# A change to a kernel

A Trainium2 kernel in raw Bass. Each change is traced through the code before it is run; then its result is given, and at the end why.

## The inputs

From the reference program:

~~~python
D_MODEL = 1024
BATCH = 1
SEQ = 1024
DEPTH = 1
DEC_BATCH = 8
DEC_SEQ = 4
PAST_LEN = 8192
PAGE_SIZE = 128
CONV_WIDTH = D_MODEL
CONV_K = 3
GDN_HEADS = 8
GDN_DK = 128
GDN_DV = 128
GDN_CONV_K = 4
GDN_CHUNK = 64
GDN_QK = GDN_HEADS * GDN_DK
GDN_V = GDN_HEADS * GDN_DV
GDN_CONV_CH = 2 * GDN_QK + GDN_V
MEM_TOKENS = 256
MEM_HEADS = 4
MEM_HEAD_DIM = D_MODEL // MEM_HEADS
MEM_Q = MEM_HEADS * MEM_HEAD_DIM
PEER_HEADS = 8
PEER_N_KEYS = 128
PEER_N_EXPERTS = PEER_N_KEYS * PEER_N_KEYS
PEER_D_KEY = 256
PEER_D_HALF = PEER_D_KEY // 2
PEER_TOPK = 16
PEER_BLOCK = 256
N_BRANCHES = 3
EPS = 1e-6
SPLITS = (CONV_WIDTH, CONV_WIDTH, CONV_WIDTH,
          GDN_QK, GDN_QK, GDN_V, GDN_V, GDN_HEADS, GDN_HEADS,
          MEM_Q, N_BRANCHES * D_MODEL)
IN_COLS = 3 * CONV_WIDTH + 2 * GDN_QK + 2 * GDN_V + 2 * GDN_HEADS + MEM_Q + N_BRANCHES * D_MODEL
kernel_name = 'hybrid_conv_gdn_mem_peer_step'
~~~

The reference program's inputs, by name, type and shape:

~~~text
x_prompt: float32 [1, 1024, 1024]
x_sample: float32 [8, 4, 1024]
mem_prompt: float32 [1, 256, 1024]
cache_mem_k: float32 [1, 8, 256, 4, 256]
cache_mem_v: float32 [1, 8, 256, 4, 256]
state_conv: float32 [1, 8, 2, 1024]
state_gdn_conv: float32 [1, 8, 3, 3072]
state_gdn: float32 [1, 8, 8, 128, 128]
norm_mix_g: float32 [1, 1024]
w_in: float32 [1, 1024, 11280]
conv_w: float32 [1, 3, 1024]
gdn_conv_w: float32 [1, 4, 3072]
gdn_a_log: float32 [1, 8]
gdn_dt_bias: float32 [1, 8]
gdn_norm_g: float32 [1, 128]
mem_norm_g: float32 [1, 1024]
w_mem_kv: float32 [1, 1024, 2048]
w_br_conv: float32 [1, 1024, 1024]
w_br_gdn: float32 [1, 1024, 1024]
w_br_mem: float32 [1, 1024, 1024]
w_out: float32 [1, 1024, 1024]
norm_ffn_g: float32 [1, 1024]
peer_w_q: float32 [1, 1024, 2048]
peer_sub_keys: float32 [1, 2, 8, 128, 128]
peer_u: float32 [1, 16384, 1024]
peer_v: float32 [1, 16384, 1024]
final_norm_g: float32 [1024]
~~~

## The kernel

This version passes the check below. Parts that the changes do not touch are left out, as marked.

~~~python
import math
from contextlib import ExitStack
import concourse.bass as bass
from concourse import mybir
P = 128
F32 = mybir.dt.float32
F32R = mybir.dt.float32r
I32 = mybir.dt.int32
U32 = mybir.dt.uint32
ALU = mybir.AluOpType
ACT = mybir.ActivationFunctionType
X = mybir.AxisListType.X
ds = bass.ds
D = 1024
KT = D // P
TP = 1024
NB, TS = 8, 4
NS = NB * TS
N = TP + NS
NCH = 3
CH = N // NCH
NT = 9
CK, GK = 3, 4
H = 8
M = 256
# ... lines 26 to 41 left out
def chunk(c):
    return slice(c * CH, (c + 1) * CH)
class Weights:
    def __init__(self, nc, ctx, name, slots_of=None, side=None):
        def sem(n):
            return nc.alloc_semaphore(f"{name}_{n}")
        if slots_of:
            self.raw, self.high, self.low = slots_of.raw, slots_of.high, slots_of.low
        else:
            self.allocate(nc, ctx, name, side)
        self.landed = [sem("landed0"), sem("landed1")]
        self.high_made = sem("high_made")
        self.low_made = sem("low_made")
        self.product_done = sem("product_done")
        self.passed = sem("passed")
    def allocate(self, nc, ctx, name, side):
        self.raw = ctx.enter_context(nc.sbuf_tensor(name + "_raw", [P, 2, KT, P], F32, side=side))
        self.high = [ctx.enter_context(nc.sbuf_tensor(f"{name}_high{s}", [P, KT, P], F32R, side=side)) for s in range(2)]
        self.low = [ctx.enter_context(nc.sbuf_tensor(f"{name}_low{s}", [P, KT, P], F32R, side=side)) for s in range(2)]
def load_weights(sp, wt, dram, column, w, s, first=False):
# ... lines 62 to 66 left out
def cut_weights(pool, wt, s, turn, w, first=False):
    pool.wait_ge(wt.landed[s], 16 * turn + 16)
    if not first:
        pool.wait_ge(wt.product_done, w - 1)
        pass_waits(pool, wt.passed)
    pool.tensor_copy(wt.high[s][:, :, :], wt.raw[:, s, :, :]).then_inc(wt.high_made, 1)
    pool.wait_ge(wt.high_made, w + 1)
    pool.tensor_tensor(wt.low[s][:, :, :], wt.raw[:, s, :, :], wt.high[s][:, :, :].bitcast(F32),
                       ALU.subtract).then_inc(wt.low_made, 1)
def multiply(pe, wt, high, low, banks, s, rows=P, cut=None, each=None):
    for n in range(NCH):
        for kk in range(KT):
            if cut and n == 0:
                pe.wait_ge(cut[0], cut[1] + kk + 1)
            if each:
                pe.wait_ge(each, KT * n + kk + 1)
            for a, b in ((wt.high[s], high), (wt.high[s], low), (wt.low[s], high)):
                last = pe.matmul(banks[0:rows, n, 0:CH], a[:, kk, 0:rows], b[:, kk, chunk(n)],
                                 start=(kk == 0 and a is wt.high[s] and b is high),
# ... lines 86 to 91 stand in the diff
    def did(self, instruction):
        instruction.then_inc(self.sem, 1)
# ... lines 94 to 102 left out
RING = 6
K_LAG = 2
def start_up(nc, k, io, tmp, xT, high, low, wt, w_ab, w_ab_high, w_ab_low, kT, v_rows, mem_flat):
# ... lines 106 to 112 left out
    with ExitStack() as ctx:
        def sb(name, shape):
            return ctx.enter_context(nc.sbuf_tensor("su_" + name, shape, F32))
# ... lines 116 to 130 left out
        landed = [sem(f"landed{s}") for s in range(RING)]
# ... lines 132 to 136 left out
        mem_normed, normed, high_made, low_made = sem("mem_normed"), sem("normed"), sem("high_made"), sem("low_made")
        product_done, kv_kept, kv_turned, rows_kept, kv_out = (
            sem("product_done"), sem("kv_kept"), sem("kv_turned"), sem("rows_kept"), sem("kv_out"))
# ... lines 140 to 226 left out
        def _(pe):
# ... lines 228 to 234 left out
            def turn(kind, t):
                arrive(kind, t)
                size = P if kind == "mem" else x_size[t]
                for half in range(2):
                    q = 2 * t + half + (0 if kind == "mem" else 2 * MT)
                    bank_free(q)
                    for c in range(4):
                        at = (4 * half + c) * P
                        last = pe.transpose(ps_t[:, q % 3, c * P:c * P + size], slot(kind, t)[0:size, at:at + P],
                                            k["ident"][0:size, 0:size])
                    last.then_inc(turned, 1)
# ... lines 246 to 398 left out
        def _(dve):
# ... lines 400 to 428 left out
            for q in range(2 * MT):
                dve.wait_ge(turned, q + 1)
                t, half = q // 2, q % 2
# ... lines 432 to 477 left out
def project_in(nc, k, io, tmp, high, low, wt, w_ab_high, w_ab_low):
# ... lines 479 to 485 left out
    with ExitStack() as ctx:
        def sb(name, shape, dt=F32):
            return ctx.enter_context(nc.sbuf_tensor(name, shape, dt))
        def sem(name):
            return nc.alloc_semaphore(name)
        ps = ctx.enter_context(nc.psum_tensor("p_in", [P, 2, 4, 512], F32))
# ... lines 492 to 536 left out
        def _(pe):
# ... lines 538 to 561 left out
            def turn_states(q):
                g, half = q // 2, q % 2
# ... lines 564 to 628 left out
        def _(dve):
# ... lines 630 to 713 left out
            for q in range(8):
                g, half = q // 2, q % 2
# ... lines 716 to 718 left out
                at = (max(g - 1, 0) * KT + 4 * half) * P
                dve.tensor_copy(dst[:, at:at + 512], ps[0:rows, q % 2, 3, :]).then_inc(states_kept, 1)
SCALE = (D // MH) ** -0.5
def load_cache(sp, io, cache, cache_in, name, b):
    sp.dma_start(cache[:, b, :, :], io[name][b].rearrange("(t p) h d -> p t (h d)", p=P)).then_inc(cache_in[b], 16)
def load_queries(sp, tmp, q, q_in, t):
    sp.dma_start(q[:, t % 2, :, :], tmp["mq"][:, :, t * P:(t + 1) * P]).then_inc(q_in[t % 2], 16)
class Programs:
    def __init__(self, sync, sync_end, gpsimd, tensor, value_sums, tensor_end, scalar, vector, vector_end, soft, stored, s_summed, s_out_kept):
        self.sync, self.sync_end, self.gpsimd, self.tensor, self.value_sums, self.tensor_end = sync, sync_end, gpsimd, tensor, value_sums, tensor_end
        self.scalar, self.vector, self.vector_end = scalar, vector, vector_end
        self.soft, self.stored, self.s_summed, self.s_out_kept = soft, stored, s_summed, s_out_kept
def attend(nc, k, io, tmp, kT, v_rows, q, qs, q_in, qs_in, banks, cache, rest):
    tiles = TP // P
    R = MH * TS
    with ExitStack() as ctx:
        def sb(name, shape, dt=F32):
            return ctx.enter_context(nc.sbuf_tensor("at_" + name, shape, dt))
        def sem(name):
            return nc.alloc_semaphore("at_" + name)
        probs = sb("probs", [P, 2, MH, M])
# ... lines 740 to 743 left out
        keysT = sb("keysT", [P, 2, KT, M])
        s_probs = sb("s_probs", [P, M])
# ... lines 746 to 753 left out
        rows_kept, rows_turned = sem("rows_kept"), sem("rows_turned")
        zeroed, padded, s_turned, s_kept_dve, s_kept_act, s_scored, s_summed, s_out_kept, s_stored, soft = (
            sem(n) for n in ("zeroed", "padded", "s_turned", "s_kept_dve", "s_kept_act", "s_scored", "s_summed",
                             "s_out_kept", "s_stored", "soft"))
        def scores_of(t):
            return banks[:, 2 * (t % 2):2 * (t % 2) + 2, :].rearrange("p b (h m) -> p (b h) m", m=M)
        probs_turned = banks[:, 4:6, :].rearrange("p b (c n) -> p (b c) n", n=P)
        values_of = banks[:, 6:8, :].rearrange("p b (c n) -> p (b c) n", n=P)
        s_scores = banks[:, 4, 0:M]
        def s_values(half):
            return banks[:, 4 * half + 3, :]
        def s_columns(c):
            return banks[:, 4 * (c // 4) + 3, (c % 4) * P:(c % 4 + 1) * P]
        def keys_bank(g):
            return banks[:, g % 4, :].rearrange("p (c n) -> p c n", n=P)
        def keys_half(g):
            return keysT[:, (g // 4) % 2, 4 * (g % 2):4 * (g % 2) + 4, (g // 2 % 2) * P:(g // 2 % 2 + 1) * P]
        def sync(sp):
            for b in range(2):
                load_cache(sp, io, cache, cache_in, "cache_mem_k", b)
# ... lines 774 to 799 left out
        def tensor(pe):
# ... lines 801 to 809 left out
            def turn(t):
                pe.wait_ge(normed, t + 1)
                if t:
                    pe.wait_ge(kept, t)
                for b in range(MH * MT):
                    last = pe.transpose(probs_turned[:, b, :], probs[:, t % 2, b // MT, (b % MT) * P:(b % MT + 1) * P], k["ident"][:, :])
                last.then_inc(turned, 1)
# ... lines 817 to 970 left out
HG = H // 2
# ... lines 972 to 976 left out
def gates_and_samples(nc, k, io, tmp, high, low, wt, w0, q, qs, q_in, qs_in):
    tiles = 3 * KT
    chunks = tiles * NCH
# ... lines 980 to 983 left out
    with ExitStack() as ctx:
        def sb(name, shape, dt=F32):
            return ctx.enter_context(nc.sbuf_tensor("gs_" + name, shape, dt))
# ... lines 987 to 991 left out
        upto, after = sb("upto", [NS, NS]), sb("after", [NS, NS])
# ... lines 993 to 1010 left out
        ps = ctx.enter_context(nc.psum_tensor("gs_ps", [P, 4, 512], F32))
# ... lines 1012 to 1022 left out
        o_copied, o_part, intra_done, o_made, o_squared, o_rooted, o_inverted, o_normed, o_turned, y_made = (
# ... lines 1024 to 1029 left out
        def wide(b, rows=slice(0, NS)):
# ... lines 1031 to 1092 left out
        def _(pe):
# ... lines 1094 to 1110 left out
            def turn(out, src, n):
                for h in range(HS):
                    last = pe.transpose(out[:, h, :], src[:, h, :], k["ident"][0:n, 0:n])
                return last
# ... lines 1115 to 1275 left out
        def _(dve):
            dve.tensor_tensor(upto[:, :], k["upto"][0:NS, 0:NS], k["same_seq"][:, :], ALU.mult).then_inc(cut, 1)
            dve.tensor_tensor(after[:, :], k["after"][0:NS, 0:NS], k["same_seq"][:, :], ALU.mult).then_inc(cut, 1)
# ... lines 1279 to 1293 left out
            def half(hf):
# ... lines 1295 to 1347 left out
                dve.scalar_tensor_tensor(out=y[:, :, :], in0=small(3, 0, P), scalar=k["gdn_gain"][:, 0:1], in1=of(z, hf),
                                         op0=ALU.mult, op1=ALU.mult).then_inc(y_made, 1)
# ... lines 1350 to 1362 left out
def delta_prompt(nc, k, io, tmp, first, first_in, wt, at, banks8, dead):
    chunks = TP // P
    NL = len(LEVELS)
    HALF = P // 2
# ... lines 1367 to 1369 left out
    with ExitStack() as ctx:
        def sb(name, columns=P):
            return [ctx.enter_context(nc.sbuf_tensor(f"dp_{name}{g}", [P, HG, columns], F32)) for g in range(2)]
        def over_dead(n, name):
            return [nc.alloc_sbuf_tensor_at(f"dp_{name}{g}", [P, HG, P], F32, offset=dead + (2 * n + g) * 4 * HG * P) for g in range(2)]
        def one(name, shape):
            return ctx.enter_context(nc.sbuf_tensor("dp_" + name, shape, F32))
# ... lines 1377 to 1384 left out
        upto_q = one("upto_q", [P, P])
        steps = one("steps", [P, P])
        decays_q = one("decays_q", [P, NT, H])
# ... lines 1388 to 1390 left out
        R = sb("R", HALF)
        v_in = sb("v_in")
        k_out, read, v_new, o_state, o, o_sq = (
            over_dead(n, name) for n, name in enumerate(("k_out", "read", "v_new", "o_state", "o", "o_sq")))
        logs, norms = one("logs", [P, 2, H]), one("norms", [P, 2, H])
        k_length, k_power = one("k_length", [P, H]), one("k_power", [P, H])
        g_step, beta_in = one("g_step", [P, H]), one("beta_in", [P, H])
        read_by, out_by, state_by, o_by = (one(n, [P, 2, H]) for n in ("read_by", "out_by", "state_by", "o_by"))
        o_ss, o_log, o_inv, o_r = (one(n, [P, H]) for n in ("o_ss", "o_log", "o_inv", "o_r"))
        banks = banks8[:, :, :].rearrange("p (g b) (h n) -> p g b h n", g=2, h=HG)
        landed = [sem("landed0"), sem("landed1")]
        z_landed = [sem("z_landed0"), sem("z_landed1")]
        stored = [sem("stored0"), sem("stored1")]
        names = ("totalled exp_made masked zeroed upto_made steps_made decays_made squared summed logged o_logged "
                 "norms_made o_inverted shifted g_stepped g_ready scaled o_scaled diffed raised beta_weighed weighted gram attn_done attn_kept "
                 "L_ready hot_made inv_made invT_made r_done r_kept grown invT_ready inv_kept "
                 "back_turned back_kept krow_done krow_kept vrow_done vrow_kept read_done read_kept v_ready v_done v_kept state_done "
                 "intra_done grow_done S_part S_ready o_part o_ready o_squared o_normed o_turned y_ready S_out").split()
        m = {n: sem(n) for n in names}
        block = ctx.enter_context(nc.Block())
        def q_of(g, s):
            return qkv[:, s, 0, g * HG:(g + 1) * HG, :]
        def k_of(g, s):
            return qkv[:, s, 1, g * HG:(g + 1) * HG, :]
        def v_of(g, s):
            return qkv[:, s, 2, g * HG:(g + 1) * HG, :]
        def S_of(g):
            return S[:, g * HG:(g + 1) * HG, :]
        def of_group(x, g):
            return x[:, g * HG:(g + 1) * HG]
        def odd_columns(x, lv):
            return x[:, :, :].rearrange("p h (c e j) -> p h c e j", e=2, j=LEVELS[lv])[:, :, :, 1, :]
        def packed(x, lv):
            return x.rearrange("p h (c j) -> p h c j", j=LEVELS[lv])
        def level_at(t, lv, g, per):
            return (t * per + lv) * 2 + g + 1
        def B(g, b):
            return banks[:, g, b, :, :]
        def R_bank(g):
            return banks[:, g, 3, :, 0:HALF]
        def grow_bank(g):
            return banks[:, g, 3, :, HALF:P]
        wide_sums = [banks[:, a, 1, :, :].rearrange("p h n -> p (h n)").rearrange("p (h n) -> p h n", n=HALF) for a in range(2)]
        shifts = banks[:, 1, 1, 0, 0:H]
        @block.sync
        def _(sp):
            def load(t, s):
                sp.dma_start(qkv[:, s, :, :, :], tmp["qkv"][:, :, ds(t * P, P)].rearrange("p (a h) n -> p a h n", h=H)).then_inc(landed[s], 16)
            def load_z(t, s):
                sp.dma_start(z[:, s, :, :], tmp["z"][:, :, ds(t * P, P)]).then_inc(z_landed[s], 16)
            def store(t):
                for g in range(2):
                    sp.wait_ge(m["y_ready"], 2 * t + g + 1)
                    sp.dma_start(tmp["yb"][:, g * HG:(g + 1) * HG, ds(t * P, P)], y[:, g, :, :]).then_inc(stored[g], 16)
            def turn(t, s):
                sp.wait_ge(m["state_done"], 2 * t + 2)
                load(t + 2, s)
                store(t)
                load_z(t + 2, s)
# ... lines 1450 to 1474 left out
        def _(pe):
# ... lines 1476 to 1479 left out
            def turn(out, src):
                for h in range(HG):
                    last = pe.transpose(out[:, h, :], src[:, h, :], k["ident"][:, :])
                return last
# ... lines 1484 to 1505 left out
            def multiply_keys(t, g, s):
                heads(B(g, 0), k_of(g, s), k_of(g, s)).then_inc(m["gram"], 1)
            def multiply_queries(t, g, s):
                heads(B(g, 1), k_of(g, s), q_of(g, s)).then_inc(m["attn_done"], 1)
# ... lines 1510 to 1519 left out
                heads(grow_bank(g), inv[g], R[g]).then_inc(m["grown"], 1)
            def turn_back(t, g):
# ... lines 1522 to 1530 stand in the diff
                    pe.wait_ge(m["L_ready"], n + 1)
                    if not first:
                        pe.wait_ge(m["S_ready"], n - 1)
                    heads(B(g, 0), k_of(g, s), S_of(g)).then_inc(m["read_done"], 1)
# ... lines 1535 to 1565 left out
                for g in range(2):
# ... lines 1567 to 1572 left out
                    heads(B(g, 1), q_of(g, s), S_of(g)).then_inc(m["state_done"], 1)
# ... lines 1574 to 1577 left out
                for g in range(2):
                    n = 2 * t + g
                    pe.wait_ge(m["v_kept"], n + 1)
                    heads(B(g, 3), k_out[g], v_new[g]).then_inc(m["grow_done"], 1)
                    if not first:
                        pe.wait_ge(m["y_ready"], n - 1)
                    elif not last:
                        pe.wait_ge(m["raised"], n + 3)
                    heads(B(g, 2), attnT[g], v_new[g]).then_inc(m["intra_done"], 1)
                if not last:
                    for g in range(2):
                        pe.wait_ge(m["o_part"], 2 * t + g + 1)
                        multiply_queries(t + 1, g, 1 - s)
            at.tensor(pe)
            totals = banks[:, 0, 0, :, :].rearrange("p h n -> p (h n)")[:, 0:3 * NT * H].rearrange("p (a c) -> p a c", a=3)
            for n, mask in enumerate(("upto", "after", "ones")):
                last = pe.matmul(totals[:, n, :], k[mask][:, :], k["glog"][:, :, :], start=True, stop=True)
            last.then_inc(m["totalled"], 1)
            for b in range(3):
                at.value_sums(pe, b)
            for g in range(2):
# ... lines 1599 to 1617 left out
            chunk_turn(1, 1)
            with pe.Fori(1, chunks // 2 - 1) as i:
                for s in range(2):
# ... lines 1621 to 1629 stand in the diff
                act.activation(sq_q[g][:, :, :], q_of(g, s), ACT.Square)
                act.activation(sq_k[g][:, :, :], k_of(g, s), ACT.Square).then_inc(m["squared"], 1)
            def square_output(t, g, s):
                act.wait_ge(m["o_ready"], 2 * t + g + 1)
                for h in range(HG):
                    at = g * HG + h
# ... lines 1636 to 1675 left out
            def chunk_turn(t, s, next_landed, first=False, last=False, second=False):
# ... lines 1677 to 1696 left out
                for g in range(2):
                    act.wait_ge(m["back_turned"], 2 * t + g + 1)
                    act.copy(inv[g][:, :, :], B(g, 0)).then_inc(m["back_kept"], 1)
                for g in range(2):
                    n = 2 * t + g
                    act.wait_ge(m["v_done"], n + 1)
                    act.copy(v_new[g][:, :, :], B(g, 0)).then_inc(m["v_kept"], 1)
            at.scalar(act)
            act.wait_ge(landed[0], 16)
            for g in range(2):
                square(0, g, 0)
            take_logs(0)
            make_norms(0, first=True)
            act.wait_ge(m["totalled"], 1)
            totals = banks[:, 0, 0, :, :].rearrange("p h n -> p (h n)")[:, 0:3 * NT * H].rearrange("p (a t h) -> p a t h", a=3, h=H)
            act.activation(k["decays"][:, :, :, :], totals, ACT.Exp).then_inc(m["exp_made"], 1)
            for g in range(2):
                raise_decays(0, g, first=True)
            chunk_turn(0, 0, 16, first=True)
            chunk_turn(1, 1, 32, second=True)
            with act.Fori(1, chunks // 2 - 1) as i:
                for s in range(2):
# ... lines 1719 to 1727 stand in the diff
            invert_output(chunks - 1)
        @block.gpsimd
        def _(pool):
# ... lines 1731 to 1756 left out
                pool.tensor_tensor(weight[g][:, :, :], over_heads(k["after"][:, :]), over_columns(of_group(beta_in, g)),
                                   ALU.mult).then_inc(m["beta_weighed"], 1)
# ... lines 1759 to 1822 left out
            scale_output(chunks - 1, 1)
        @block.vector
        def _(dve):
            def of(name, t, g):
                return k[name][:, ds(t, 1), g * HG:(g + 1) * HG].rearrange("p o h -> p (o h)")
            def decays(n, t, g):
                return k["decays"][:, n:n + 1, ds(t, 1), g * HG:(g + 1) * HG].rearrange("p a o h -> p (a o h)")
            def step_gates(t):
                dve.wait_ge(m["shifted"], t + 1)
                glog = k["glog"][:, ds(t, 1), :].rearrange("p o h -> p (o h)")
                dve.tensor_tensor(g_step[:, :], shifts, glog, ALU.add).then_inc(m["g_stepped"], 1)
# ... lines 1834 to 1845 stand in the diff
                mask = sibling[:, lv, :].unsqueeze(1).broadcast_to([P, HG, HALF])
                dve.tensor_tensor(R[g][:, :, :], R_bank(g), mask, ALU.mult).then_inc(m["r_kept"], 1)
            def extend(t, lv, g):
                dve.wait_ge(m["grown"], level_at(t, lv - 1, g, NL - 1))
                at = odd_columns(invT[g], lv)
                dve.tensor_tensor(at, at, packed(grow_bank(g), lv), ALU.subtract).then_inc(m["invT_ready"], 1)
# ... lines 1852 to 1855 left out
            def keep_k_out(t, g, s):
                dve.wait_ge(m["krow_done"], 2 * t + g + 1)
                dve.tensor_tensor(k_out[g][:, :, :], B(g, 2), over_columns(of_group(out_by[:, s, :], g)), ALU.mult).then_inc(m["krow_kept"], 1)
            def keep_v_in(t, g):
                dve.wait_ge(m["vrow_done"], 2 * t + g + 1)
                dve.tensor_tensor(v_in[g][:, :, :], B(g, 2), over_columns(of("beta", t, g)), ALU.mult).then_inc(m["vrow_kept"], 1)
# ... lines 1862 to 1864 left out
                dve.tensor_tensor(o_state[g][:, :, :], B(g, 1), over_columns(of_group(state_by[:, s, :], g)), ALU.mult).then_inc(m["o_part"], 1)
# ... lines 1866 to 1870 left out
                dve.tensor_tensor(S_of(g), S_of(g), B(g, 3), ALU.add).then_inc(m["S_ready"], 1)
# ... lines 1872 to 1966 left out
            with dve.Fori(1, chunks // 2 - 1) as i:
                for s in range(2):
# ... lines 1969 to 1982 stand in the diff
            pe.wait_ge(cut[0], cut[1] + kk + 1)
        for n in range(NCH):
            for a, b in ((wt.high[s], high), (wt.high[s], low), (wt.low[s], high)):
                last = pe.matmul(banks[:, n, 0:CH], a[:, kk, :], b[:, kk, chunk(n)],
                                 start=(kk == 0 and a is wt.high[s] and b is high),
                                 stop=(kk == KT - 1 and a is wt.low[s]))
        if kk == KT - 1:
            last.then_inc(wt.product_done, 1)
        elif row_done:
            last.then_inc(row_done, 1)
NEXT_MADE = 2
def merge_branches(nc, k, io, tmp, raw, first_in, high, low, wt, wt_next, gain, wide, square_banks):
# ... lines 1995 to 1997 left out
    with ExitStack() as ctx:
        def sb(name, shape, dt=F32):
            return ctx.enter_context(nc.sbuf_tensor("mb_" + name, shape, dt))
        def sem(name):
            return nc.alloc_semaphore("mb_" + name)
        ps = wide
        x2T = sb("x2T", [P, KT, N])
        gate = sb("gate", [P, 2, N])
        part = sb("part", [P, 2, N])
# ... lines 2007 to 2017 left out
        high_made, low_made, row_done, gated, merged_done, last_merged = (
            sem(n) for n in ("high_made", "low_made", "row_done", "gated", "merged_done", "last_merged"))
        first_high, first_low = sem("first_high"), sem("first_low")
# ... lines 2021 to 2031 left out
        def _(sp):
            def next_raw(st, c):
                if st:
                    sp.wait_ge(low_made, KT * (st - 1) + c + 1)
                else:
                    sp.wait_ge(first_low, KT * (NCH - 1) + c + 1)
                src = tmp[stages[st + 1][0]] if st < 2 else tmp["xT"]
                sp.dma_start(raw[:, ds(c, 1), :], src[:, ds(c, 1), :]).then_inc(raw_in, 16)
            for st, (_, name) in enumerate(stages):
# ... lines 2041 to 2046 stand in the diff
                        next_raw(st, 2 * i + u)
            def store(n):
                sp.wait_ge(gated, W0 + KT * (n + 1))
                sp.dma_start(tmp["x2T"][:, :, chunk(n)], x2T[:, :, chunk(n)]).then_inc(x2_out, 16)
            for u in range(units):
# ... lines 2052 to 2054 left out
                else:
                    sp.wait_ge(wt.low_made, w - 2)
# ... lines 2057 to 2059 left out
            for u in range(2):
                sp.wait_ge(wt.low_made, W0 + units - 2 + u)
                load_weights(sp, wt_next, io["peer_w_q"], u * P, u, u, first=True)
            store(NCH - 1)
            sp.wait_ge(x2_out, 16 * NCH)
        @block.gpsimd
        def _(pool):
# ... lines 2067 to 2069 left out
            for u in range(2, units):
                _, _, w = unit(u)
                pool.wait_ge(w_raised, u - 1)
                pool.tensor_tensor(w_low[u % 3][:, :, :], w_raw[u % 3], w_high[u % 3][:, :, :].bitcast(F32),
                                   ALU.subtract).then_inc(wt.low_made, 1)
# ... lines 2075 to 2088 stand in the diff
                with pe.Fori(1, KT // 2 - 1) as i:
                    for s in range(2):
                        w = st * KT + 2 * i + s
                        pe.wait_ge(wt.low_made, w + 1)
                        pe.wait_ge(gated, w - 1)
                        multiply(pe, wt, high, low, ps[:, s, :, :], s)
                for s in range(2):
                    w = st * KT + KT - 2 + s
                    pe.wait_ge(wt.low_made, w + 1)
                    pe.wait_ge(gated, w - 1)
# ... lines 2099 to 2331 left out
DC = 2
CD = ND // DC
SUMMED = G - 1
HEAD_TILES = 4
# ... lines 2336 to 2350 left out
class Acts:
    def __init__(self, nc, ctx, banks):
        def sb(name, shape, dt=F32):
            return ctx.enter_context(nc.sbuf_tensor("ea_" + name, shape, dt))
        def sem(name):
            return nc.alloc_semaphore("ea_" + name)
        self.u_raw = sb("u_raw", [P, 2, D])
        self.uT_high = [sb(f"uT_high{s}", [P, KT, P], F32R) for s in range(2)]
        self.uT_low, self.u_plain = zip(*[rounded(nc, ctx, f"ea_uT_low{s}", [P, KT, P]) for s in range(2)])
        self.coef = sb("coef", [P, 2, ND])
        self.banks = banks
        self.u_in, self.u_passed = [sem("u_in0"), sem("u_in1")], sem("u_passed")
        self.uT_high_made, self.uT_low_made = sem("uT_high_made"), sem("uT_low_made")
        self.chunk_done, self.chunk_kept = sem("chunk_done"), sem("chunk_kept")
        self.stored = [sem("stored0"), sem("stored1")]
class Gathered:
    def __init__(self, nc, ctx, high_plain, low_plain):
        def sb(name, shape, dt=F32):
            return ctx.enter_context(nc.sbuf_tensor("gt_" + name, shape, dt))
        def columns(of, t):
            return of[:, :, t * P:(t + 1) * P]
        self.index = sb("index", [P, G, P], U32)
        self.gate = sb("gate", [P, G, P])
        self.h_row = [columns(high_plain, t) for t in range(G)]
        self.sum_row = [columns(low_plain, t) for t in range(G)]
        self.x2T = low_plain[:, :, 0:GT]
        self.act = high_plain[:, 0:G, SUMMED * P:(SUMMED + 1) * P]
# ... lines 2378 to 2386 left out
def act_chunk(pe, acts, high, low, e, s, n, first=False):
# ... lines 2388 to 2397 left out
def raise_u(act, acts, e, nth, s, first=False):
# ... lines 2399 to 2402 left out
def gelu_chunk(act, acts, tmp, e, nth, s, n, first=False):
# ... lines 2404 to 2414 left out
def top_experts(nc, k, io, tmp, high, low, room, picks, wt, acts, gt, wide):
# ... lines 2416 to 2418 left out
    with ExitStack() as ctx:
# ... lines 2420 to 2423 left out
        prod, ps = wide[:, 0, :, :], wide[:, 1, :, :]
# ... lines 2425 to 2585 left out
        def _(act):
# ... lines 2587 to 2604 left out
            def act_tiles(i, u, first=False):
                half = HEAD_TILES // 2 * i + u
# ... lines 2607 to 2654 left out
        def _(dve):
# ... lines 2656 to 2691 left out
            def select(h, own, between=None, first=False):
                for a0, a1, nb, at0 in ((0, TOP_A, TOPK, 0), (TOP_A, TOPK, TOP_B, WIDE)):
                    one = top[0][:, :, a0:a1].unsqueeze(3).broadcast_to([P, NT, a1 - a0, nb])
                    two = top[1][:, :, 0:nb].unsqueeze(2).broadcast_to([P, NT, a1 - a0, nb])
# ... lines 2696 to 2800 left out
def spread_gates(nc, k, io, tmp, high, low, room, picks, wt, acts, gt):
# ... lines 2802 to 2813 left out
    with ExitStack() as ctx:
# ... lines 2815 to 2825 left out
        ps = ctx.enter_context(nc.psum_tensor("sg_ps", [P, SLOTS, UN, P], F32))
# ... lines 2827 to 2830 left out
        landed = [sem(f"landed{r}") for r in range(RING)]
# ... lines 2832 to 2855 left out
        def _(dve):
# ... lines 2857 to 2862 left out
            def round_of(i, first=False):
# ... lines 2864 to 2867 left out
                for r in range(units):
# ... lines 2869 to 2875 left out
                    if r % (per_chunk * DC) == per_chunk:
                        e, half, s = tile_of(i, r // (per_chunk * DC))
# ... lines 2878 to 2887 left out
        def _(pe):
# ... lines 2889 to 2896 left out
            def round_of(i, first=False):
                for r in range(units):
                    if r % per_chunk == 0:
                        j, n = r // per_chunk // DC, r // per_chunk % DC
                        e, half, s = tile_of(i, j)
# ... lines 2902 to 2907 left out
        def _(act):
# ... lines 2909 to 2912 left out
            def round_of(i, first=False):
                for r in range(units):
                    if r % per_chunk == 0:
                        j, n = r // per_chunk // DC, r // per_chunk % DC
                        e, half, s = tile_of(i, j)
# ... lines 2918 to 2930 left out
        def _(sp):
            sp.dma_start(gt.x2T, tmp["x2T"][:, :, 0:GT]).then_inc(x2_in, 16)
            def store_part(i, bs, q, at):
                sp.wait_ge(kept, at)
                part = slice(q * P // PARTS, (q + 1) * P // PARTS)
# ... lines 2936 to 2954 left out
def experts(nc, k, io, tmp, high, low, yT, acts, wt, gt, gates_stored):
# ... lines 2956 to 2964 left out
    with ExitStack() as ctx:
# ... lines 2966 to 3012 left out
        def _(sp):
# ... lines 3014 to 3033 left out
            def turn(g, last=False):
                if not last:
                    load_live_u(g + 1, 0)
                load_gates(live(g, 0), (s_low_made, 2 * g + 2))
                if not last:
                    load_live_u(g + 1, 1)
                    load_kept(g + 1, 0, 2 * g + 2)
                    load_gates(2 * g + 2, (l_weighed, 2 * g + 2))
                    for s in range(2):
                        load_v(g + 1, s)
                    load_kept(g + 1, 1, 2 * g + 3)
                    for s in range(2):
                        load_live_v(g, s, lv_plain, lv_in, (multiplied, KT * (g + 1)))
# ... lines 3047 to 3092 left out
        def _(pe):
# ... lines 3094 to 3100 left out
            def values(g, first=False):
# ... lines 3102 to 3106 left out
                for c in range(KT):
                    bank = c % 3
# ... lines 3109 to 3147 left out
            def turn(g):
                products(g, 0)
                products(g, 1)
                values(g)
# ... lines 3152 to 3160 left out
        def _(act):
# ... lines 3162 to 3189 left out
            def turn(g, first=False, last=False):
                if not first:
                    for s in range(2):
                        round_live(g - 1, s)
                if first:
                    gelu(g, 0, first)
                for s in range(2):
                    raise_v(g, s)
                if first:
                    for t in range(G):
                        act.wait_ge(x2_turned, t + 1)
                        act.copy(gt.sum_row[t], out_banks[t]).then_inc(sums_here, 1)
                for s in range(2):
                    round_stash(g, s)
                if not first:
                    gelu(g, 0)
                    for s in range(2):
                        raise_live_v(g - 1, s)
                if not last:
                    raise_live_u(g + 1, 0)
                gelu(g, 1, first)
                raise_dots(g)
                if not last:
                    raise_live_u(g + 1, 1)
# ... lines 3214 to 3239 left out
        def _(dve):
# ... lines 3241 to 3293 left out
            def turn(g, first=False, last=False):
# ... lines 3295 to 3406 left out
def build(nc, io):
# ... lines 3408 to 3412 left out
    with ExitStack() as ctx:
        def sb(name, shape, dt=F32):
            return ctx.enter_context(nc.sbuf_tensor(name, shape, dt))
        k = dict(ones=sb("ones", [P, P]), eps=sb("eps", [P, 1]), ident=sb("ident", [P, P]),
                 iota_i=sb("iota_i", [P, P], I32), iota=sb("iota", [P, P]), upto=sb("upto", [P, P]),
                 after=sb("after", [P, P]), same_seq=sb("same_seq", [NS, NS]), chan_a=sb("chan_a", [P, KT, 32]),
                 gdn_gain=sb("gdn_gain", [P, 1]), dt_bias=sb("dt_bias", [P, H]),
# ... lines 3420 to 3422 left out
        with nc.cleanup_on_exit(), ExitStack() as streams:
# ... lines 3424 to 3431 left out
            with nc.cleanup_on_exit(), ExitStack() as part:
                k["chan_g"] = part.enter_context(nc.sbuf_tensor("chan_g", [P, 3 * KT, 32], F32))
                w_ab_high, w_ab_low = (part.enter_context(nc.sbuf_tensor(n, [P, KT, 2 * H], F32R)) for n in ("w_ab_high", "w_ab_low"))
                high = part.enter_context(nc.sbuf_tensor("h_high", [P, KT, N], F32R))
                low = part.enter_context(nc.sbuf_tensor("h_low", [P, KT, N], F32R))
                wt = Weights(nc, part, "w_in")
                with nc.sbuf_tensor("xT", [P, KT, N], F32) as xT, nc.sbuf_tensor("w_ab", [P, KT, 2 * H], F32) as w_ab:
# ... lines 3439 to 3441 left out
                gates_and_samples(nc, k, io, tmp, high, low, wt, BEFORE_GATES, q, qs, q_in, qs_in)
            yT = streams.enter_context(nc.sbuf_tensor("yT", [P, KT, N], F32, side="right"))
            wt_merge = Weights(nc, streams, "w_mb", side="right")
            wt_keys = Weights(nc, streams, "w_tk", slots_of=wt_merge)
            first_in = [nc.alloc_semaphore(f"ya_in{kk}") for kk in range(KT)]
            with nc.cleanup_on_exit(), ExitStack() as part:
                rest = part.enter_context(ExitStack())
                rest.enter_context(nc.sbuf_tensor("at_cache_rest", [P, MT, D], F32, side="right"))
                cache = nc.alloc_sbuf_tensor_at("at_cache", [P, NB, MT, D], F32, offset=nc.sbuf_top)
                banks8 = part.enter_context(nc.psum_tensor("at_banks", [P, 8, 512], F32))
                at = attend(nc, k, io, tmp, kT, v_rows, q, qs, q_in, qs_in, banks8, cache, rest)
                for name, shape in (("decays", [P, 3, NT, H]), ("beta_decay", [P, NT, H])):
                    k[name] = part.enter_context(nc.sbuf_tensor(name, shape, F32))
                delta_prompt(nc, k, io, tmp, yT, first_in, wt_merge, at, banks8, dead)
            memory.close()
            with ExitStack() as late:
                with nc.cleanup_on_exit(), ExitStack() as part:
                    high, high_plain = rounded(nc, part, "h2_high", [P, KT, N])
                    low, low_plain = rounded(nc, part, "h2_low", [P, KT, N])
                    banks = part.enter_context(nc.psum_tensor("ea_banks", [P, DC, 512], F32))
                    shared = ExitStack()
                    wide = shared.enter_context(nc.psum_tensor("wide", [P, 2, NCH, 512], F32))
                    merge_branches(nc, k, io, tmp, yT, first_in, high, low, wt_merge, wt_keys, gain(FFN), wide, banks)
                    acts = Acts(nc, part, banks)
                    gt = Gathered(nc, part, high_plain, low_plain)
                    with nc.sbuf_tensor("picks", [P, 2 * NT * TOPK * TOPK], F32) as picks:
                        top_experts(nc, k, io, tmp, high, low, yT, picks, wt_keys, acts, gt, wide)
                        shared.close()
# ... lines 3470 to 3492 left out
~~~

## The check

Each version is built for the chip and then run in the instruction-level simulator with its race detector on. The run must end, and the outputs must be finite and agree with the reference within bounds. A version can fail by a data race, a semaphore race, a deadlock, NaN or inf, wrong values, a read of memory that it has not written, or a refusal by the build. The simulator fills memory that was never written with NaN and refuses most reads of bytes that still belong to an earlier tile.

## Change 1, to the kernel above

~~~diff
--- before.py
+++ after.py
@@ -86,6 +86,12 @@
                                  stop=(kk == KT - 1 and a is wt.low[s]))
         if n == NCH - 1:
             last.then_inc(wt.product_done, 1)
+def multiply_plain(pe, wt, first, first_in, out, n, kks):
+    for kk in kks:
+        pe.wait_ge(first_in[kk], 16)
+        last = pe.matmul(out, wt.raw[:, 0, kk, :], first[:, kk, chunk(n)], start=(kk == 0), stop=(kk == KT - 1))
+    return last
+EARLY = KT // 2
 class Steps:
     def __init__(self, eng, sem, base=0):
         self.eng, self.sem, self.base, self.n = eng, sem, base, 0
@@ -1522,9 +1528,12 @@
                 pe.wait_ge(m["invT_ready"], level_at(t, TOP - 2, g, NL - 1))
                 pe.wait_ge(m["read_kept"], 2 * t + g + 1)
                 turn(B(g, 0), invT[g]).then_inc(m["back_turned"], 1)
-            def turn_output(n, g):
+            def turn_output(n, g, bank=None):
                 pe.wait_ge(m["o_normed"], n + 1)
-                turn(B(g, 2), o[g]).then_inc(m["o_turned"], 1)
+                turn(B(g, 2) if bank is None else bank, o[g]).then_inc(m["o_turned"], 1)
+            def merge_first(n, kks):
+                pe.wait_ge(wt.landed[0], 16)
+                multiply_plain(pe, wt, first, first_in, banks8[:, 2 + n, 0:CH], n, kks)
             def chunk_turn(t, s, first=False, last=False):
                 for g in range(2):
                     n = 2 * t + g
@@ -1621,9 +1630,15 @@
                     chunk_turn(2 * i + s, s)
             chunk_turn(chunks - 2, 0)
             chunk_turn(chunks - 1, 1, last=True)
+            merge_first(2, range(KT))
+            pe.wait_ge(m["S_ready"], 2 * chunks - 1)
+            merge_first(1, range(EARLY))
             for g in range(2):
                 pe.wait_ge(m["o_ready"], 2 * chunks - 1 + g)
-                turn_output(2 * chunks - 2 + g, g)
+                pe.wait_ge(m["o_part"], 2 * chunks - 1)
+                turn_output(2 * chunks - 2 + g, g, bank=B(0, g))
+            merge_first(1, range(EARLY, KT))
+            merge_first(0, range(EARLY))
         @block.scalar
         def _(act):
             def square(t, g, s):
@@ -1719,9 +1734,8 @@
                     chunk_turn(2 * i + s, s, 16 * i + 16 + 16 * s)
             chunk_turn(chunks - 2, 0, 16 * (chunks // 2))
             chunk_turn(chunks - 1, 1, None, last=True)
-            for u in range(2):
-                act.wait_ge(wt.landed[u], 16)
-                act.copy(wt.high[u][:, :, :], wt.raw[:, u, :, :]).then_inc(wt.high_made, 1)
+            act.wait_ge(wt.landed[1], 16)
+            act.copy(wt.high[1][:, :, :], wt.raw[:, 1, :, :]).then_inc(wt.high_made, 2)
             for g in range(2):
                 square_output(chunks - 1, g, 1)
             take_output_logs(chunks - 1)
@@ -1834,12 +1848,12 @@
             def norm_output(t, g):
                 dve.wait_ge(m["o_scaled"], t + 1)
                 dve.tensor_tensor(o[g][:, :, :], o[g][:, :, :], over_columns(of_group(o_r, g)), ALU.mult).then_inc(m["o_normed"], 1)
-            def finish_output(t, g, s, z_in, first=False):
+            def finish_output(t, g, s, z_in, first=False, bank=None):
                 dve.wait_ge(m["o_turned"], 2 * t + g + 1)
                 dve.wait_ge(z_landed[s], z_in)
                 if not first:
                     dve.wait_ge(stored[g], 16 * t)
-                dve.scalar_tensor_tensor(out=y[:, g, :, :], in0=B(g, 2), scalar=k["gdn_gain"][:, 0:1],
+                dve.scalar_tensor_tensor(out=y[:, g, :, :], in0=B(g, 2) if bank is None else bank, scalar=k["gdn_gain"][:, 0:1],
                                          in1=z[:, s, g * HG:(g + 1) * HG, :], op0=ALU.mult, op1=ALU.mult).then_inc(m["y_ready"], 1)
             def keep_couple(t, lv, g):
                 dve.wait_ge(m["r_done"], level_at(t, lv - 1, g, NL - 1))
@@ -1969,14 +1983,13 @@
                     chunk_turn(2 * i + s, s, 16 * i + 16 * s)
             chunk_turn(chunks - 2, 0, 16 * (chunks // 2 - 1))
             chunk_turn(chunks - 1, 1, 16 * (chunks // 2), "last")
-            for u in range(2):
-                dve.wait_ge(wt.high_made, u + 1)
-                dve.tensor_tensor(wt.low[u][:, :, :], wt.raw[:, u, :, :], wt.high[u][:, :, :].bitcast(F32),
-                                  ALU.subtract).then_inc(wt.low_made, 1)
+            dve.wait_ge(wt.high_made, 2)
+            dve.tensor_tensor(wt.low[1][:, :, :], wt.raw[:, 1, :, :], wt.high[1][:, :, :].bitcast(F32),
+                              ALU.subtract).then_inc(wt.low_made, 2)
             for g in range(2):
                 norm_output(chunks - 1, g)
             for g in range(2):
-                finish_output(chunks - 1, g, 1, 16 * (chunks // 2))
+                finish_output(chunks - 1, g, 1, 16 * (chunks // 2), bank=B(0, g))
 def multiply_by_rows(pe, wt, high, low, banks, s, cut=None, row_done=None):
     for kk in range(KT):
         if cut:
@@ -2041,6 +2054,7 @@
                 if st == 0:
                     for c in range(2):
                         next_raw(0, c)
+                    sp.wait_ge(wt.product_done, 1)
                 with sp.Fori(1 if st == 0 else 0, KT // 2) as i:
                     for u in range(2):
                         load_weights(sp, wt, io[name], (2 * i + u) * P, st * KT + 2 * i + u, u)
@@ -2075,14 +2089,15 @@
         @block.tensor
         def _(pe):
             def branch(st):
-                for s in range(2):
+                if st == 0:
+                    multiply_plain(pe, wt, raw, first_in, ps[:, 0, 0, 0:CH], 0, range(EARLY, KT)).then_inc(wt.product_done, 1)
+                    pe.wait_ge(wt.low_made, 2)
+                    multiply(pe, wt, high, low, ps[:, 1, :, :], 1, each=first_low)
+                for s in range(2 if st else 0):
                     w = st * KT + s
                     pe.wait_ge(wt.low_made, w + 1)
-                    if st:
-                        pe.wait_ge(gated, w - 1)
-                    if s == 0 and st == 0:
-                        multiply(pe, wt, high, low, ps[:, s, :, :], s, each=first_low)
-                    elif s == 0:
+                    pe.wait_ge(gated, w - 1)
+                    if s == 0:
                         multiply_by_rows(pe, wt, high, low, ps[:, s, :, :], s, cut=(low_made, KT * (st - 1)))
                     else:
                         multiply(pe, wt, high, low, ps[:, s, :, :], s)
~~~

### Trace

1. The hunks in order.
 - `multiply_plain` and `EARLY = 4`: plain fp32 matmuls of `wt.raw[:, 0]` by `first`, waiting on `first_in[kk]`.
 - `turn_output` takes a bank. `merge_first(n, kks)` writes `banks8[:, 2 + n, 0:CH]`.
 - The PE tail adds `merge_first` calls for n = 2, 1, 0, with waits on `S_ready` and `o_part`, and moves the last transposes to `B(0, g)`.
 - The ACT tail copies slot 1 only, `high_made` +2.
 - `finish_output` takes a bank.
 - The DVE tail subtracts slot 1 only, `low_made` +2, and its last `finish_output` reads `B(0, g)`.
 - `merge_branches` SP: `sp.wait_ge(wt.product_done, 1)` before the loop.
 - `merge_branches` PE: unit 0 is finished by `multiply_plain(..., range(EARLY, KT))`; unit 1 takes `each=first_low`.

2. Operands. CH = 1056/3 = 352 fp32 columns, 1408 bytes, inside one 2 KiB bank. `wt.raw[:, 0, kk, :]` is [128, 128] F32 and `first[:, kk, chunk(n)]` is [128, 352] F32. Both operands are in SBUF, the output in PSUM, and both inputs share a dtype. Plain fp32 operands already occur in the `k["glog"]` matmul. `wt.high[s]` is a copy of `wt.raw[:, s]` with the same index order, so `raw` is the right stationary layout. Legal.

3. Bank map. `banks` is `(g b)` with b = 0..3, so B(g, b) is bank 4g+b. `merge_first(2)` uses bank 4 = B(1,0), `merge_first(1)` bank 3 = B(0,3), `merge_first(0)` bank 2 = B(0,2). The last transposes use bank 0 = B(0,0) and bank 1 = B(0,1).

4. Is bank 4 still being read at `merge_first(2)`? The last printed reader is `act.copy(v_new[g], B(g, 0))` with `v_kept`. In the final `chunk_turn` PE waits `v_kept >= n + 1` for both groups (15, then 16) before the grow products. Banks 0 and 4 are therefore both released.

5. Is bank 3 free for `merge_first(1, range(4))`? It holds the state growth of group 0, read by `S_of(g) + B(g, 3)`, which increments `S_ready`. `pe.wait_ge(S_ready, n - 1)` elsewhere shows a count of 2t+g+1 per update. With chunks = 8, t = 7, g = 0 gives 15, and the new wait is `2 * chunks - 1` = 15. DVE needs `grow_done`, already issued by PE, for that update. The wait closes the hazard.

6. Bank 1 for the second transpose: its reader is `o_state[g] = B(g,1) * ...`, which increments `o_part`. For t = 7, g = 0 the count is 15, exactly the added wait. `wide_sums[0]` is also bank 1. Its printed definition serves norm sums; the lines that use it in the last chunk are left out, but no later chunk exists to prepare. Bank 0 was released in step 4.

7. Bank 2 for `merge_first(0, range(4))`: it held `intra_done` for group 0. PE has waited `o_ready` 15 and then 16 before it. `o_ready` follows the combining of intra and state output, though those DVE lines are left out. The passing tail overwrote B(0,2) behind that same `o_ready` 15, where the previous chunk's transpose read is covered by `y_ready >= n - 1` = 13 before the intra product. The old last reader of bank 2, `finish_output` for g = 0, now reads bank 0, so there is no conflict.

8. Do transposes and DVE reads collide? PE writes bank 0, then 1, then 3, then 2. DVE reads bank 0 after `o_turned` 15 and bank 1 after 16. After those counts PE touches neither bank again in this block. Each `finish_output` operand has shape [128, 4, 128], as before.

9. Accumulation bits. The Trainium skill's PSUM page says `first_mm` clears the whole bank on the quadrants written, and later matmuls add where the bit is set. Bank 3: kk 0..3 with start at kk 0, transposes to banks 0 and 1, then kk 4..7 without start. Bank 4 runs kk 0..7 at once. Bank 2 gets kk 0..3 here. The three groups lie in three distinct banks, so no start clears another.

10. Does bank 2 continue in the next function? `at_banks` occupies all 8 banks, so nothing else is live in PSUM at that point. Its part closes; then `ea_banks` takes [P, 2, 512], banks 0-1, and `wide` [P, 2, 3, 512], banks 2-7. `ps[:, 0, n]` is then bank 2+n: n = 0, 1, 2 are banks 2, 3, 4, matching `banks8[:, 2 + n]`. kk 4..7 go to `ps[:, 0, 0, 0:CH]` without start and add onto kk 0..3. The skill page says data and bits persist. The tensor name differs while the physical bytes were written; aliased handles such as `high_plain` already exist here in SBUF. How the simulator treats a freed PSUM handle is not printed, so this stays as residual risk.

11. Inputs at PE's tail. `wt.landed[0] >= 16`: the old ACT tail waited the same before `square_output`, on which the final stores depend, so that load is issued before the last store. The issue of the `first_in` loads is left out. If they stood behind the final `store`, PE would block before its transposes. The printed lines do not show that, and `first`, `first_in` and `wt` already come together into `delta_prompt`.

12. ACT and DVE slot 1. ACT waits `landed[1]`, copies, adds 2 to `high_made`; DVE waits 2, subtracts, adds 2 to `low_made`. Totals remain 2 and 2, so later waits (`w + 1`, `w - 2`) see the same values. Could slot 0 of `high` or `low` be read unwritten? The w = 0 multiply is removed (`range(2 if st else 0)`), and w = 2 waits `low_made >= 3` after slot 0 is cut. Closed.

13. Merge PE. `multiply_plain` ends with `product_done` = 1. Banks 3 and 4 were written by earlier PE matmuls, and the tensor page says matmuls complete in program order, so product 1 covers all three chunks. Then `low_made >= 2` and `multiply(..., 1, each=first_low)` writes banks 5-7 and gives product 2. `each` waits 8n+kk+1, up to 24, so the rounded chunks are still awaited by the first consumer of `high` and `low`. The loop then starts at w = 2 with `gated >= 1`, freeing `ps[:, 0]`. In the other branches both removed arms reappear: `gated` wait, then rows or plain multiply.

14. Overwrites of `raw` and `wt.raw[:, 0]`. The plain product reads `raw[:, 4..7]` and `wt.raw[:, 0]`. SP before its wait reloads only `raw` columns c = 0 and 1, after `first_low` 17 and 18; this block's plain matmuls do not read those. Those of kk 0..3 ran in the previous block, behind `cleanup_on_exit`. From i = 1, loads of w = 2 into slot 0 and c = 2.. follow `product_done >= 1`. That wait covers both.

15. Can the SP wait lock up? `product_done` 1 needs only `first_in[4..7]` and PE issue, no later SP load. `next_raw` waits on `first_low`, made from already loaded data. No cycle appears.

16. Values. Plain fp32 replaces high·high + high·low + low·high for the first 128 output columns, so accuracy should be no worse. Chunk n uses the same columns.

17. Forecast: no fault in the printed code. The riskiest access is the accumulation in `ps[:, 0, 0, 0:CH]` over the partial sum left in bank 2 under another handle. The allocation order (2 banks, then `wide`) and the start at kk 0 in `merge_first(0, range(EARLY))` close it. The remaining doubt is the unseen issue point of the `first_in` loads and the simulator's view of that handle.

Verdict before the run: it passes the check (chance of passing: 80 in 100).

### Result

The version read memory that it had not written, or went out of bounds.

~~~text
RuntimeError: Attempt to read data for psum tensor wide (id: 10) accessed memory that's potentially conflicting with
  - at_banks (line 3466, 
~~~

## Trying a fix

Step 10 found it as residual risk: line 3466 of the changed file allocates `at_banks`, and the message, cut after it, refuses a read through `wide`. `merge_first` leaves its sums in banks 2 to 4 of `at_banks`, which `merge_branches` continues as `ps[:, 0]`.

~~~diff
--- before.py
+++ after.py
@@ -3460,9 +3460,10 @@
             wt_keys = Weights(nc, streams, "w_tk", slots_of=wt_merge)
             first_in = [nc.alloc_semaphore(f"ya_in{kk}") for kk in range(KT)]
+            carried = ExitStack()
+            banks8 = carried.enter_context(nc.psum_tensor("at_banks", [P, 8, 512], F32))
             with nc.cleanup_on_exit(), ExitStack() as part:
                 rest = part.enter_context(ExitStack())
                 rest.enter_context(nc.sbuf_tensor("at_cache_rest", [P, MT, D], F32, side="right"))
                 cache = nc.alloc_sbuf_tensor_at("at_cache", [P, NB, MT, D], F32, offset=nc.sbuf_top)
-                banks8 = part.enter_context(nc.psum_tensor("at_banks", [P, 8, 512], F32))
                 at = attend(nc, k, io, tmp, kT, v_rows, q, qs, q_in, qs_in, banks8, cache, rest)
                 for name, shape in (("decays", [P, 3, NT, H]), ("beta_decay", [P, NT, H])):
@@ -3474,8 +3475,10 @@
                     high, high_plain = rounded(nc, part, "h2_high", [P, KT, N])
                     low, low_plain = rounded(nc, part, "h2_low", [P, KT, N])
+                    merge_wide = banks8[:, 2:8, :].rearrange("p (a n) c -> p a n c", a=2)
+                    merge_branches(nc, k, io, tmp, yT, first_in, high, low, wt_merge, wt_keys, gain(FFN), merge_wide, banks8[:, 0:2, :])
+                    carried.close()
                     banks = part.enter_context(nc.psum_tensor("ea_banks", [P, DC, 512], F32))
                     shared = ExitStack()
                     wide = shared.enter_context(nc.psum_tensor("wide", [P, 2, NCH, 512], F32))
-                    merge_branches(nc, k, io, tmp, yT, first_in, high, low, wt_merge, wt_keys, gain(FFN), wide, banks)
                     acts = Acts(nc, part, banks)
                     gt = Gathered(nc, part, high_plain, low_plain)
~~~

The partial sums are now written, continued and read through one live tensor. PSUM stays at 8 banks: `at_banks` closes before `ea_banks` (2) and `wide` (6) open. New risks: left-out lines of `merge_branches` may need a tensor rather than a view, or `top_experts` may read sums that the merge left in PSUM; neither is likely. A race hidden behind the refused read is also possible. Chance of passing: 80 in 100.

The patched version read memory that it had not written, or went out of bounds.

~~~text
RuntimeError: Attempt to read data for psum tensor wide (id: 10) accessed memory that's potentially conflicting with
  - at_banks (line 3463, 
~~~

### A second try, on top of the first

The run shows the first cause stands but its patch fell short. Line 3463 of the patched file is again the `at_banks` allocation, moved up; no number of a reading line is in the cut message. `wide` (id 10) now opens only after `merge_branches`, so the refused read comes later, likely in `top_experts`, where `prod, ps = wide[:, 0, :, :], wide[:, 1, :, :]`. Some bytes read there were last written under `at_banks`. Formerly merge and `top_experts` shared `wide`; the first patch moved only merge to a view and so made a second boundary. Which left-out line reads them is not printed. The repair needs one tensor through both functions: the views of `banks8` go to `top_experts` and `Acts` too, and `ea_banks` opens when `at_banks` closes, before the next PSUM user.

~~~diff
--- before.py
+++ after.py
@@ -3475,15 +3475,14 @@
                     high, high_plain = rounded(nc, part, "h2_high", [P, KT, N])
                     low, low_plain = rounded(nc, part, "h2_low", [P, KT, N])
-                    merge_wide = banks8[:, 2:8, :].rearrange("p (a n) c -> p a n c", a=2)
-                    merge_branches(nc, k, io, tmp, yT, first_in, high, low, wt_merge, wt_keys, gain(FFN), merge_wide, banks8[:, 0:2, :])
-                    carried.close()
-                    banks = part.enter_context(nc.psum_tensor("ea_banks", [P, DC, 512], F32))
-                    shared = ExitStack()
-                    wide = shared.enter_context(nc.psum_tensor("wide", [P, 2, NCH, 512], F32))
+                    banks = banks8[:, 0:DC, :]
+                    wide = banks8[:, DC:8, :].rearrange("p (a n) c -> p a n c", a=2)
+                    merge_branches(nc, k, io, tmp, yT, first_in, high, low, wt_merge, wt_keys, gain(FFN), wide, banks)
                     acts = Acts(nc, part, banks)
                     gt = Gathered(nc, part, high_plain, low_plain)
                     with nc.sbuf_tensor("picks", [P, 2 * NT * TOPK * TOPK], F32) as picks:
                         top_experts(nc, k, io, tmp, high, low, yT, picks, wt_keys, acts, gt, wide)
-                        shared.close()
+                        carried.close()
+                        banks = part.enter_context(nc.psum_tensor("ea_banks", [P, DC, 512], F32))
+                        acts.banks = banks
                         gates_stored = spread_gates(nc, k, io, tmp, high, low, yT, picks, wt_merge, acts, gt)
                     experts(nc, k, io, tmp, high, low, yT, acts, wt_merge, gt, gates_stored)
~~~

No `wide` tensor is left, so every read from `delta_prompt` through `top_experts` names the tensor that wrote it. `ea_banks` still takes banks 0 and 1, leaving six for `spread_gates`. The new risk is a chunk product that `top_experts` might leave in `acts.banks` for `spread_gates` to read; each function likely finishes its own chunks. A later fault that the refused reads hid weighs about as much. Chance of passing: 72 in 100.

The patched version passed the check.

The run bears out that one tensor through both functions satisfies the check; the patched version was not run on a chip. The patch mends tensor ownership only: PE likely uses the same banks in the same order as in the failing version, so it rather quiets the check than alters the program. It gives up no part of the change. That `top_experts` makes the second refused read remains a guess at left-out lines. If it does, the first try was wrong to call such a read unlikely.

## Why change 1 failed

The deciding rule is in the check's text: most reads of bytes that still belong to an earlier tile are refused. Before the change all of merge unit 0 was started, accumulated and consumed within `merge_branches`, under the tensor passed in as `wide`, so nothing crossed from `delta_prompt` in PSUM.

The rule bites on most reads of bytes written under one tensor through a later one that has not rewritten them; a handover behind which the new tensor is written first is not refused. The first try removed the one into `merge_branches` and put a new one behind it, and a read through the new tensor was refused in turn. One tensor kept open through `top_experts` leaves neither.

The Trainium skill's PSUM page says data and `has_written` bits persist. If `wide` sits at banks 2 to 7 in the failing version, as the allocation order suggests, a chip would likely add correctly (not run); the objection shown is the checker's.

The trace in hindsight. Step 10 reached the place and left it as residual risk, saying that the simulator's treatment of a freed PSUM handle "is not printed". It argued from the chip's persistence, whereas the check adds its own rule on bytes of an earlier tile, and that rule is printed.

The comparison with `high_plain` was no support, since the body of `rounded` is left out and nothing printed shows a freed tensor there.

Step 10 mapped banks 2 to 4 but weighed the change of handle only for bank 2. Banks 3 and 4 are the plainer case: `multiply_plain(..., ps[:, 0, 0, 0:CH], 0, range(EARLY, KT))` touches only n = 0, so n = 1 and n = 2 of unit 0 are never written under `wide` before they are consumed.

Step 17 then said the allocation order and the start at kk 0 "close it". Neither bears on ownership. The bank map of step 3 holds, and the patched version keeps it.

To carry over. When a change leaves a PSUM partial sum for a later part of the kernel, check that the writer and every later accumulator or reader use the same allocated tensor, for each bank. Equal physical banks do not satisfy a checker that tracks ownership. A repair that moves the boundary between two tensors needs the same check at its new place.
